# A change to a kernel

A Trainium2 kernel in raw Bass. Each change is traced through the code before it is run; then its result is given, and at the end why.

## The inputs

From the reference program:

~~~python
D_MODEL = 1024
BATCH = 1
SEQ = 256
DEPTH = 2
GRID_W = 64
CTX_LEN = 256
EPS = 1e-6
F32 = jnp.float32
SSD_HEADS = 8
SSD_HEAD_DIM = 64
SSD_INNER = SSD_HEADS * SSD_HEAD_DIM
SSD_GROUPS = 2
SSD_STATE = 128
SSD_CHUNK = 128
SSD_CONV = 3
SSD_GN = SSD_GROUPS * SSD_STATE
SSD_XB = SSD_INNER + SSD_GN
SSD_CONV_DIM = SSD_XB + SSD_GN
ATTN_HEADS = 8
ATTN_KV_HEADS = 2
ATTN_HEAD_DIM = 64
ATTN_Q_PER_KV = ATTN_HEADS // ATTN_KV_HEADS
ATTN_INNER = ATTN_HEADS * ATTN_HEAD_DIM
ATTN_KV_INNER = ATTN_KV_HEADS * ATTN_HEAD_DIM
ATTN_BLOCK = 128
ATTN_SCALE = ATTN_HEAD_DIM ** -0.5
ROPE_THETA = 10000.0
ROPE_AXIS_DIM = ATTN_HEAD_DIM // 2
HY_WIDTH = 512
HY_CONV = 3
HY_BANDS = 16
HY_EMB = 1 + 2 * HY_BANDS
HY_HIDDEN = 64
HY_FAST_DECAY_PCT = 0.3
HY_SLOW_DECAY_PCT = 1.5
HY_TARGET = 1e-2
D_MIX = SSD_INNER + ATTN_INNER + HY_WIDTH
D_FF = ((8 * D_MODEL // 3 + 255) // 256) * 256
N_MOD = 6
OFF_K = 0
OFF_V = OFF_K + ATTN_KV_INNER
OFF_XB = OFF_V + ATTN_KV_INNER
~~~

The reference program's inputs, by name, type and shape:

~~~text
x: float32 [1, 256, 1024]
c: float32 [1, 1024]
ctx: float32 [1, 256, 1024]
c_ctx: float32 [1024]
w_mod: float32 [2, 1024, 6144]
b_mod: float32 [2, 6144]
norm1_g: float32 [2, 1024]
w_in: float32 [2, 1024, 3856]
ssd_conv_w: float32 [2, 3, 1024]
ssd_conv_b: float32 [2, 1024]
ssd_a_log: float32 [2, 2, 8]
ssd_dt_bias: float32 [2, 2, 8]
ssd_d: float32 [2, 8]
ssd_norm_g: float32 [2, 512]
q_norm_g: float32 [2, 64]
k_norm_g: float32 [2, 64]
attn_norm_g: float32 [2, 512]
hy_conv_w: float32 [2, 3, 1536]
hy_conv_b: float32 [2, 1536]
hy_w1: float32 [2, 33, 64]
hy_b1: float32 [2, 64]
hy_freq: float32 [2, 64]
hy_w2: float32 [2, 64, 64]
hy_b2: float32 [2, 64]
hy_w3: float32 [2, 64, 1024]
hy_bias: float32 [2, 512]
hy_norm_g: float32 [2, 512]
w_out: float32 [2, 1536, 1024]
norm2_g: float32 [2, 1024]
w_gu: float32 [2, 1024, 5632]
w_down: float32 [2, 2816, 1024]
final_g: float32 [1024]
~~~

## The kernel

This version passes the check below. Parts that the changes do not touch are left out, as marked.

~~~python
import numpy as np
import concourse.bass as bass
from concourse import mybir
from contextlib import ExitStack
F32 = mybir.dt.float32
F32R = mybir.dt.float32r
ACT = mybir.ActivationFunctionType
ALU = mybir.AluOpType
AX_X = mybir.AxisListType.X
P = 128
D = 1024
L = 256
T = 2 * L
DEPTH = 2
KD = D // P
EPS = 1e-6
HEADS, HD = 8, 64
QKW = (HEADS + 2) * HD
GN = 256
NFREQ = 4
DFF = 2816
MODB = 6 * KD
CW = 256
OFF_K, OFF_XB, OFF_DT, OFF_C, OFF_Q, OFF_Z, OFF_HY = 0, 256, 1024, 1040, 1296, 1808, 2320
V_BMOD, V_N1, V_N2, V_SSDG, V_ATTG, V_HYG, V_SCB, V_HCB, V_FIN = 0, 48, 56, 64, 68, 72, 76, 84, 96
NA = 104
V_SCW, V_HCW, V_C, V_CC = NA, NA + 24, NA + 60, NA + 68
NB = 76
NV = NA + NB
W_IN = ([("xbc", OFF_XB + CW * i, i) for i in range(3)] + [("xbc", OFF_C, 3)]
# ... lines 31 to 33 left out
FFN = [(0, 6), (6, 5)]
STAGES = [("in", 15, 15), ("out", 8, 4), ("gu0", 12, 12), ("down0", 8, 4), ("gu1", 10, 10), ("down1", 8, 4)]
def plan():
    at, g, q = {}, 0, 0
    for l in range(DEPTH):
        for name, chunks, pairs in STAGES:
            at[l, name] = (g, q)
            g, q = g + chunks, q + pairs
    return at
PLAN = plan()
LAST_CHUNK = PLAN[DEPTH - 1, "down1"][0] + 7
HALF = 4 * CW
SMALL_LOADS = 48
CONV_CHUNKS = sum(kind in ("xbc", "hy") for kind, _, _ in W_IN)
CONV_BANK = (5, 6, 7, 0)
MODS = DEPTH * MODB // 2
MODS_BEFORE, MODS_IN = 11, 15
PV_BEFORE = (0, 8 * T // P)
def ffn_at(l, part):
    return l * sum(n for _, n in FFN) + sum(n for _, n in FFN[:part])
def constants():
# ... lines 55 to 80 left out
    row, col = np.repeat(np.arange(L // 64), 64).astype(f4), np.tile(np.arange(64), L // 64).astype(f4)
# ... lines 82 to 86 left out
def backbone(nc, x, c, ctx_in, c_ctx, w_mod, b_mod, norm1_g, w_in, ssd_conv_w, ssd_conv_b, ssd_a_log,
# ... lines 88 to 90 left out
    with ExitStack() as stack:
        base = (nc.sbuf_base + 63) // 64 * 64
        KB = 1024
        def at(name, kb, shape, dt=F32):
            return nc.alloc_sbuf_tensor_at(name, [P] + shape, dt, offset=base + int(kb * KB))
        def sem(name):
            return stack.enter_context(nc.semaphore(name))
        xT = at("xT", 0, [KD, T])
# ... lines 99 to 105 left out
        spec = at("spec", 172, [5, 512])
# ... lines 107 to 113 left out
        vecT = at("vecT", 198, [DEPTH, NV])
        modv = at("modv", 199.5, [DEPTH, MODB, 2])
        amod = at("amod", 200.25, [DEPTH, 2, KD, 2])
        qkg = at("qkg", 200.5, [DEPTH, 2, HD])
        wdt = at("wdt", 201.5, [8, 16])
        wdt_hi, wdt_lo = at("wdt_hi", 202, [8, 16], F32R), at("wdt_lo", 202.5, [8, 16], F32R)
        bc16 = at("bc16", 203, [DEPTH, 3, 16])
        cact = at("cact", 203.5, [KD, 2])
        hyc = at("hyc", 203.625, [4])
        (dtr, dab, dmx, dt, adt, cs, ncs, tot, wst, ecs, etot) = (
            at(n, 203.75 + 0.25 * i, [4, 16]) for i, n in enumerate(
                ("dtr", "dab", "dmx", "dt", "adt", "cs", "ncs", "tot", "wst", "ecs", "etot")))
        st4 = at("st4", 206.5, [4])
        sm = at("sm", 206.5625, [3, 16])
        rs40 = at("rs40", 206.8125, [4, 10])
        eps1 = at("eps1", 207, [1])
        t_w1, t_w2, t_w3 = at("t_w1", 48, [HD]), at("t_w2", 48.25, [HD]), at("t_w3", 48.5, [D])
        t_arg, t_k, t_h = at("t_arg", 52.5, [L]), at("t_k", 53.5, [L]), at("t_h", 54.5, [2, L])
        t_filt = at("t_filt", 57, [2, D])
        t_feats, t_decay = at("t_feats", 72, [L]), at("t_decay", 73, [2, 512])
        t_sum, t_diff = at("t_sum", 77, [2, 512]), at("t_diff", 81, [2, 512])
        t_hyb = at("t_hyb", 85, [512])
        sqr, hf = at("sqr", 48, [2, T]), at("hf", 52, [2, T])
        hm, rstd = at("hm", 56, [2, T]), at("rstd", 60, [T])
        lnt = at("lnt", 62, [T])
        x_nat = at("x_nat", 16, [4, D])
        stag = at("stag", 32, [DEPTH, 2, P])
        y_nat = at("y_nat", 16, [2, D])
# ... lines 142 to 164 left out
        ps = stack.enter_context(nc.psum_tensor("ps", [P, 8, 512], F32))
        MOD, STAT = 4, 5
        ident, ones, trif, trib = (c_sq[:, i, :] for i in range(4))
# ... lines 168 to 173 left out
        mod_done = sem("mod_done")
        consts_full, x_full, small_full, hyw_full = sem("consts_full"), sem("x_full"), sem("small_full"), sem("hyw_full")
        wdt_full, wdt_hi_done, wdt_split = sem("wdt_full"), sem("wdt_hi_done"), sem("wdt_split")
        out_stored = sem("out_stored")
        conv_init = sem("conv_init")
        ffn_hi, ffn_lo = sem("ffn_hi"), sem("ffn_lo")
        reached = {e: sem(f"{e}_reached") for e in ("pe", "act", "dve")}
        S = {name: sem(name) for name in (
            "x_transposed", "xT_ready", "vec_transposed", "cact_ready",
            "filt_psum", "arg_ready", "sine_ready", "taps_ready", "spectra_psum",
            "squares", "square_summed", "rstd_ready", "hm_ready", "h_hi_ready", "h_ready", "dt_psum",
            "dt_abs", "softplus_tail", "adt_ready", "cums_psum", "decays_arg", "xs_transposed", "xsn_ready",
            "bnat_ready", "g_cst_psum", "g_cst_ready", "cum_rows", "diff_ready", "decay_exp", "mt_ready",
            "y_head_done", "state_ready", "yoff_psum", "xw_ready", "state_psum", "y_gated", "y_rms", "y_normed",
            "feat_psum", "f_hi_ready",
            "head_ss", "head_rms", "heads_ready", "heads_transposed", "qkT_ready", "scores", "row_max",
# ... lines 190 to 193 left out
        class Program:
            def __init__(self, eng, me):
                self.eng, self.me = eng, me
                self.made, self.seen, self.points = {}, {}, 0
            def sig(self, ins, name):
                self.made[name] = self.made.get(name, 0) + 1
                ins.then_inc(S[name], 1)
            def after(self, name, k=1):
                self.seen[name] = self.seen.get(name, 0) + k
                self.eng.wait_ge(S[name], self.seen[name])
            def own(self, name):
                self.eng.wait_ge(S[name], self.made[name])
            def link(self, ins):
                self.sig(ins, f"{self.me}_link")
            def settle(self):
                self.own(f"{self.me}_link")
            def chain(self, ins):
                self.link(ins)
                self.settle()
            def barrier(self):
                self.points += 1
                self.eng.drain().then_inc(reached[self.me], 1)
                for e in ("pe", "act", "dve"):
                    if e != self.me:
                        self.eng.wait_ge(reached[e], self.points)
        def tokens(l):
            return T if l == 0 else L
        def tile_orders(d):
            return (2, 3, 0, 1) if d == 0 else (3, 2, 1, 0)
        def per_head(src, t, d):
            return src[:, t, 8 * d:8 * d + 8].unsqueeze(2).to_broadcast([P, 8, HD])
        def heads(ap):
            return ap.rearrange("p (h d) -> p h d", d=HD)
        block = stack.enter_context(nc.Block())
        @block.sync
        def _(sp):
            sp.dma_start(x_nat[:, 0:2, :], x[0].rearrange("(t p) d -> p t d", p=P)).then_inc(x_full, 16)
            sp.dma_start(x_nat[:, 2:4, :], ctx_in[0].rearrange("(t p) d -> p t d", p=P)).then_inc(x_full, 16)
            for dst, src in ((c_sq, k_sq), (c_fwd, k_fwd), (c_inv, k_inv), (c_rope, k_rope)):
                sp.dma_start(dst[:], src).then_inc(consts_full, 16)
            def load_mod(m, i=0):
                if m >= 2:
                    sp.wait_ge(mod_done, i * 2 + (m - 1))
                src = w_mod[m // 24].rearrange("(k p) n -> p k n", p=P)
                sp.dma_start(m_raw[:, m % 2, :].rearrange("p (k n) -> p k n", n=CW),
                             src[:, :, bass.ds(i * (2 * CW) + (m % 24) * CW, CW)]).then_inc(m_full[m % 2], 16)
            def load_w(g, src, nk, step=0):
                if g >= 2:
                    sp.wait_ge(w_lo_pool, step + (g - 1))
                    sp.wait_ge(w_lo_dve, step + (g - 1))
                sp.dma_start(w_raw[:, g % 2, 0:nk * CW].rearrange("p (k n) -> p k n", n=CW), src)\
                    .then_inc(w_full[g % 2], 16)
            def load_small(l):
                for dst, src in ((t_w1[0:33, :], hy_w1[l]), (t_w2[0:64, :], hy_w2[l]), (t_w3[0:64, :], hy_w3[l]),
                                 (hyc[0:64, 0:1], hy_b1[l].rearrange("(p o) -> p o", o=1)),
                                 (hyc[0:64, 1:2], hy_freq[l].rearrange("(p o) -> p o", o=1)),
                                 (hyc[0:64, 2:3], hy_b2[l].rearrange("(p o) -> p o", o=1)),
                                 (t_hyb[0:1, :], hy_bias[l].rearrange("(o n) -> o n", o=1)),
                                 (t_feats[0:33, :], k_feats), (t_decay[:], k_decay)):
                    sp.dma_start(dst, src).then_inc(hyw_full, 16)
                sp.dma_start(wdt[:], w_in[l].rearrange("(k p) n -> p k n", p=P)[:, :, OFF_DT:OFF_DT + 16])\
                    .then_inc(wdt_full, 16)
            def load_in(l, j):
                load_w(PLAN[l, "in"][0] + j, w_in[l].rearrange("(k p) n -> p k n", p=P)[:, :, W_IN[j][1]:W_IN[j][1] + CW], 8)
            for l in range(DEPTH):
                if l == 1:
                    load_in(1, 0)
                    load_in(1, 1)
                    for e in ("pe", "act", "dve"):
                        sp.wait_ge(reached[e], 8)
                load_small(l)
                if l == 0:
                    load_in(0, 0)
                    load_in(0, 1)
                    for m in range(MODS_BEFORE + 1):
                        load_mod(m)
                for j in range(2, len(W_IN)):
# ... lines 271 to 280 left out
                for part, (c0, n) in enumerate(FFN):
# ... lines 282 to 291 left out
                    with sp.Fori(0, 2) as i:
                        for j in range(4):
                            k0 = 2 * c0 + n * (j % 2)
                            load_w(g + j, src[:, k0:k0 + n, bass.ds(i * (2 * CW) + (j // 2) * CW, CW)], n, i * 4)
            sp.wait_ge(S["y_nat_ready"], 1)
            sp.dma_start(out[0].rearrange("(t p) d -> p t d", p=P), y_nat[:]).then_inc(out_stored, 16)
            sp.wait_ge(out_stored, 16)
        @block.gpsimd
        def _(pool):
            def split(g, step=0):
                pool.wait_ge(w_hi_done, step * 2 + (2 * g + 1))
                nc.gpsimd.tensor_tensor(w_lo[:, g % 2, 0:HALF], w_raw[:, g % 2, 0:HALF],
                                        w_hi[:, g % 2, 0:HALF].bitcast(F32), ALU.subtract).then_inc(w_lo_pool, 1)
            for l in range(DEPTH):
                pool.wait_ge(wdt_full, 16 * (l + 1))
                nc.gpsimd.tensor_copy(wdt_hi[:], wdt[:]).then_inc(wdt_hi_done, 1)
                pool.wait_ge(wdt_hi_done, l + 1)
                nc.gpsimd.tensor_tensor(wdt_lo[:], wdt[:], wdt_hi[:].bitcast(F32), ALU.subtract).then_inc(wdt_split, 1)
                g = PLAN[l, "in"][0]
                for j in range(len(W_IN)):
# ... lines 312 to 318 left out
        def _(pe):
# ... lines 320 to 322 left out
            def mod_step(m, step, i=0):
                j, k = step // KD, step % KD
                if step == 0:
                    pe.wait_ge(m_full[m % 2], i * 16 + 16 * (m // 2 + 1))
                last = mm(ps[:, MOD, bass.ds(i * 8 + (4 * m + 2 * j), 2)], m_raw[:, m % 2, k * CW + j * P:k * CW + (j + 1) * P],
                          cact[:, k, :], start=(k == 0), stop=(k == KD - 1))
                if step == 2 * KD - 1:
                    last.then_inc(mod_done, 1)
            def mods(first, chunks):
                for m in range(first, first + chunks):
                    for step in range(2 * KD):
                        mod_step(m, step)
            def product(g, q, first, final, nk, k0, n, hi, lo, step=0, half=0, token_tiles=None, mod=None):
                pe.wait_ge(w_lo_pool, step + (g + 1))
                pe.wait_ge(w_lo_dve, step + (g + 1))
                if first and q >= 2:
                    pe.wait_ge(pair_free[q % 2], half + q // 2)
                b, s = 2 * (q % 2), g % 2
                if token_tiles is None:
# ... lines 342 to 364 left out
            def project(l, stage, nk, n):
                g0, q0 = PLAN[l, stage]
                with pe.Fori(0, 2) as i:
                    for j in range(4):
                        product(g0 + j, q0 + j // 2, j % 2 == 0, j % 2 == 1, nk, nk * (j % 2), n, f_hi, f_lo,
                                step=i * 4, half=i)
            def stats(n):
                for k in range(KD):
                    p.after("squares")
                    p.sig(mm(ps[:, STAT, 0:n], ones, sqr[:, k % 2, 0:n], start=(k == 0), stop=(k == KD - 1)), "square_summed")
            def to_features(nat, tiles):
                for f in range(4):
                    for t in range(tiles):
                        last = transpose(ps[:, f, t * P:(t + 1) * P], nat[:, t, f * P:(f + 1) * P], ident)
                    p.sig(last, "feat_psum")
            pe.wait_ge(consts_full, 64)
            pe.wait_ge(x_full, 32)
            for k in range(KD):
                if k >= 4:
                    p.after("xT_ready")
                for t in range(4):
                    last = transpose(ps[:, k % 4, t * P:(t + 1) * P], x_nat[:, t, k * P:(k + 1) * P], ident)
                p.sig(last, "x_transposed")
            pe.wait_ge(small_full, 16 * SMALL_LOADS)
            for l in range(DEPTH):
                transpose(ps[:, 6, l * NV:l * NV + NA], stag[0:NA, l, 0, :], ident[0:NA, 0:NA])
                last = transpose(ps[:, 6, l * NV + NA:(l + 1) * NV], stag[0:NB, l, 1, :], ident[0:NB, 0:NB])
            p.sig(last, "vec_transposed")
            p.after("cact_ready")
            for l in range(DEPTH):
                n = tokens(l)
                tiles = n // P
                p.barrier()
                pe.wait_ge(hyw_full, 16 * 9 * (l + 1))
                p.sig(mm(ps[0:64, 6, 0:L], t_w1[0:33, :], t_feats[0:33, :], start=True, stop=True), "filt_psum")
                if l == 0:
                    mods(0, 2)
                p.after("sine_ready")
                p.sig(mm(ps[0:64, 7, 0:L], t_w2[0:64, :], t_h[0:64, 0, :], start=True, stop=True), "filt_psum")
                if l == 0:
                    mods(2, 2)
                p.after("sine_ready")
                for t in range(2):
                    for j in range(2):
                        last = mm(ps[:, 2 * t + j, :], t_h[0:64, 1, t * P:(t + 1) * P], t_w3[0:64, j * 512:(j + 1) * 512],
                                  start=True, stop=True)
                p.sig(last, "filt_psum")
                if l == 0:
                    mods(4, 4)
                p.after("taps_ready")
                for b, col, src in ((0, 0, t_sum), (1, P, t_sum), (2, 4 * P, t_diff), (3, 3 * P, t_diff), (6, 5 * P, t_sum)):
                    for t in range(2):
                        last = mm(ps[:, b, :], c_fwd[:, t, col:col + P], src[:, t, :], start=(t == 0), stop=(t == 1))
                p.sig(last, "spectra_psum")
                p.barrier()
                stats(T)
                pe.wait_ge(wdt_split, l + 1)
                for t in range(4):
                    for k in range(KD):
                        if t == 0:
                            if l == 0 and k < MODS_BEFORE - 8:
                                mods(8 + k, 1)
                            p.after("h_ready")
                        tok, o = slice(t * P, (t + 1) * P), ps[:, 6, t * 16:(t + 1) * 16]
# ... lines 429 to 561 left out
                for part, (c0, cnt) in enumerate(FFN):
# ... lines 563 to 567 left out
                    m += 2 * cnt
                    pe.wait_ge(ffn_lo, ffn_at(l, part) + cnt)
                    project(l, f"down{part}", cnt, n)
                p.barrier()
# ... lines 572 to 576 left out
                p.sig(last, "y_fin_psum")
        @block.scalar
        def _(act):
            A = nc.scalar.activation
            p = Program(act, "act")
            loads = []
            for l in range(DEPTH):
                for row, v, cnt in ((V_BMOD, b_mod[l], 48), (V_N1, norm1_g[l], 8), (V_N2, norm2_g[l], 8),
                                    (V_SSDG, ssd_norm_g[l], 4), (V_ATTG, attn_norm_g[l], 4), (V_HYG, hy_norm_g[l], 4),
                                    (V_SCB, ssd_conv_b[l], 8), (V_HCB, hy_conv_b[l], 12), (V_FIN, final_g, 8)):
                    loads.append((stag[row:row + cnt, l, 0, :], v.rearrange("(j p) -> j p", p=P)))
                for row, v, cnt in ((V_SCW, ssd_conv_w[l], 24), (V_HCW, hy_conv_w[l], 36)):
                    for w in range(3):
                        loads.append((stag[row - NA + w * cnt // 3:row - NA + (w + 1) * cnt // 3, l, 1, :],
                                      v[w].rearrange("(j p) -> j p", p=P)))
                for row, v in ((V_C, c[0]), (V_CC, c_ctx)):
                    loads.append((stag[row - NA:row - NA + 8, l, 1, :], v.rearrange("(j p) -> j p", p=P)))
                for dst, v, cnt in ((bc16[:, l, 0, 0:8], ssd_dt_bias[l, 0], 8), (bc16[:, l, 0, 8:16], ssd_dt_bias[l, 1], 8),
                                    (bc16[:, l, 1, 0:8], ssd_a_log[l, 0], 8), (bc16[:, l, 1, 8:16], ssd_a_log[l, 1], 8),
                                    (bc16[:, l, 2, 0:8], ssd_d[l], 8), (qkg[:, l, 0, :], q_norm_g[l], HD),
                                    (qkg[:, l, 1, :], k_norm_g[l], HD)):
                    loads.append((dst, v.rearrange("(o h) -> o h", o=1).to_broadcast([P, cnt])))
            assert len(loads) == SMALL_LOADS, len(loads)
            for dst, src in loads:
                act.dma_start(dst, src).then_inc(small_full, 16)
            def norm(n, src):
                for k in range(KD):
                    if k >= 2:
                        p.after("square_summed")
                    p.sig(A(sqr[:, k % 2, 0:n], src[:, k, 0:n], ACT.Square), "squares")
                p.after("square_summed", 2)
                p.chain(A(lnt[:, 0:n], ps[:, STAT, 0:n], ACT.Ln, scale=1.0 / D, bias=eps1[:, 0:1]))
                p.sig(A(rstd[:, 0:n], lnt[:, 0:n], ACT.Exp, scale=-0.5), "rstd_ready")
            def round_h(n):
                for k in range(KD):
                    p.after("hm_ready")
                    p.sig(A(h_hi[:, k, 0:n], hm[:, k % 2, 0:n], ACT.Copy), "h_hi_ready")
            def round_features(l, blk0, gcol, n):
                for f in range(4):
                    p.after("feat_psum")
                    p.sig(A(f_hi[:, blk0 + f, 0:n], ps[:, f, 0:n], ACT.Identity, scale=vecT[:, l, gcol + f:gcol + f + 1]), "f_hi_ready")
            def token_rms(nat, scratch, tiles, name):
                for t in range(tiles):
                    p.chain(A(scratch, nat[:, t, :], ACT.Square, accum_out=st4[:, t:t + 1]))
                p.chain(A(st4[:, 0:tiles], st4[:, 0:tiles], ACT.Ln, scale=1.0 / 512, bias=eps1[:, 0:1]))
                p.sig(A(st4[:, 0:tiles], st4[:, 0:tiles], ACT.Exp, scale=-0.5), name)
            def round_w(g, step=0, half=0):
                act.wait_ge(w_full[g % 2], half * 16 + 16 * (g // 2 + 1))
                if g >= 2:
                    act.wait_ge(w_used, step + (g - 1))
                for a in (0, HALF):
                    A(w_hi[:, g % 2, a:a + HALF], w_raw[:, g % 2, a:a + HALF], ACT.Copy).then_inc(w_hi_done, 1)
            for k in range(KD):
                p.after("x_transposed")
                p.sig(A(xT[:, k, :], ps[:, k % 4, :], ACT.Copy), "xT_ready")
            p.after("vec_transposed")
            p.link(A(vecT[:].rearrange("p l v -> p (l v)"), ps[:, 6, 0:DEPTH * NV], ACT.Copy))
            act.wait_ge(small_full, 16 * SMALL_LOADS)
            for l in range(DEPTH):
                p.link(A(bc16[:, l, 1, :], bc16[:, l, 1, :], ACT.Exp))
            p.settle()
            A(cact[:, :, 0], vecT[:, 0, V_C:V_C + 8], ACT.Silu)
            p.sig(A(cact[:, :, 1], vecT[:, 0, V_CC:V_CC + 8], ACT.Silu), "cact_ready")
            for l in range(DEPTH):
                n = tokens(l)
                tiles = n // P
                p.barrier()
                for i in range(2):
                    p.after("arg_ready")
                    p.sig(A(t_h[0:64, i, :], t_arg[0:64, :], ACT.Sin), "sine_ready")
                p.barrier()
                if l == 0:
                    round_w(0)
                    round_w(1)
                norm(T, xT)
                round_h(T)
                g0, q0 = PLAN[l, "in"]
                waiting = None
                for j, (kind, col, idx) in enumerate(W_IN):
                    g, q = g0 + j, q0 + j
                    b = 2 * (q % 2)
                    round_w(g + 2)
                    if kind in ("xbc", "hy"):
                        act.wait_ge(w_used, g + 1)
                        for jj in range(2):
                            blk = 2 * idx + jj
# ... lines 663 to 669 left out
                            A(dst, ps[:, b + jj, 0:wide], ACT.Identity, scale=vecT[:, l, wc:wc + 1],
                              bias=vecT[:, l, bc:bc + 1]).then_inc(conv_init, 1)
                    if waiting is not None:
                        wq, wi, ww = waiting
                        act.wait_ge(pair_free[wq % 2], wq // 2 + 1)
                        p.link(A(xbc[:, 2 * wi:2 * wi + 2, 0:ww], xbc[:, 2 * wi:2 * wi + 2, 0:ww], ACT.Silu))
                    waiting = (q, idx, T if idx < 3 else n) if kind == "xbc" else None
                    if kind == "z":
                        act.wait_ge(w_used, g + 1)
                        for bb in range(tiles // 2):
                            last = A(zs[:, 2 * bb:2 * bb + 2, idx * CW:(idx + 1) * CW],
# ... lines 681 to 742 left out
                def round_stage(stage):
                    g0 = PLAN[l, stage][0]
                    last = l == DEPTH - 1 and stage == "down1"
                    with act.Fori(0, 1 if last else 2) as i:
                        for j in range(4):
                            round_w(g0 + j + 2, i * 4, i * 2)
                    if last:
                        for j in range(4, 6):
                            round_w(g0 + j + 2)
# ... lines 752 to 755 left out
                for part, (c0, cnt) in enumerate(FFN):
                    g0, q0 = PLAN[l, f"gu{part}"]
                    bg = 2 * (q0 % 2)
                    with act.Fori(0, cnt) as i:
                        round_w(g0 + 2, i * 2, i)
                        A(gate[:, :, 0:n], ps[:, bg:bg + 2, 0:n], ACT.Silu).then_inc(pair_free[q0 % 2], 1)
                        round_w(g0 + 3, i * 2, i)
                        act.wait_ge(pair_free[(q0 + 1) % 2], i + ((q0 + 1) // 2 + 1))
                        A(f_hi[:, bass.ds(i * 2, 2), 0:n], hidden[:, :, 0:n], ACT.Copy).then_inc(ffn_hi, 1)
                    round_stage(f"down{part}")
                p.barrier()
            norm(L, xT)
        @block.vector
        def _(dve):
            V = nc.vector
            TT, TS, STT = V.tensor_tensor, V.tensor_scalar, V.scalar_tensor_tensor
            p = Program(dve, "dve")
            def modulated(l, which, n):
                p.after("rstd_ready")
                def rest(k):
                    p.after("h_hi_ready")
                    p.sig(TT(h_lo[:, k, 0:n], hm[:, k % 2, 0:n], h_hi[:, k, 0:n].bitcast(F32), ALU.subtract), "h_ready")
                for k in range(KD):
                    if k >= 2:
                        rest(k - 2)
                        p.own("h_ready")
                    p.chain(TT(hf[:, k % 2, 0:n], xT[:, k, 0:n], rstd[:, 0:n], ALU.mult))
                    for s in range(n // L):
                        ins = TS(hm[:, k % 2, s * L:(s + 1) * L], hf[:, k % 2, s * L:(s + 1) * L],
                                 amod[:, l, which, k, s:s + 1], modv[:, l, 24 * which + k, s:s + 1], ALU.mult, ALU.add)
                    p.sig(ins, "hm_ready")
                rest(KD - 2)
                rest(KD - 1)
            def split_w(g, step=0):
                dve.wait_ge(w_hi_done, step * 2 + (2 * g + 2))
                TT(w_lo[:, g % 2, HALF:2 * HALF], w_raw[:, g % 2, HALF:2 * HALF],
                   w_hi[:, g % 2, HALF:2 * HALF].bitcast(F32), ALU.subtract).then_inc(w_lo_dve, 1)
            def split_features(l, blk0, gcol, n):
                for f in range(4):
                    p.after("feat_psum")
                    p.after("f_hi_ready")
                    STT(out=f_lo[:, blk0 + f, 0:n], in0=ps[:, f, 0:n], scalar=vecT[:, l, gcol + f:gcol + f + 1],
                        in1=f_hi[:, blk0 + f, 0:n].bitcast(F32), op0=ALU.mult, op1=ALU.subtract)
            def read_mod(l, b0, b1):
                o = l * 2 * MODB
                src = ps[:, MOD, o:o + 2 * MODB].rearrange("p (b s) -> p b s", s=2)
                for s in range(2):
                    p.link(TT(modv[:, l, b0:b1, s], src[:, b0:b1, s], vecT[:, l, V_BMOD + b0:V_BMOD + b1], ALU.add))
                p.settle()
            def scale_mod(l, which):
                for s in range(2):
                    p.link(STT(out=amod[:, l, which, :, s], in0=modv[:, l, 24 * which + 8:24 * which + 16, s], scalar=1.0,
                               in1=vecT[:, l, V_N1 + 8 * which:V_N1 + 8 * which + 8], op0=ALU.add, op1=ALU.mult))
                p.settle()
            def residual(l, stage, gate_blk, n):
                g0, q0 = PLAN[l, stage]
                def two_pairs(i, splits):
                    for pr in range(2):
                        q = q0 + pr
                        b = 2 * (q % 2)
                        if splits > 2 * pr:
                            split_w(g0 + 2 * pr + 2, i * 4)
                        dve.wait_ge(w_used, i * 4 + (g0 + 2 * pr + 2))
                        for jj in range(2):
                            blk = 2 * pr + jj
                            for s in range(n // L):
                                res = xT[:, bass.ds(i * 4 + blk, 1), s * L:(s + 1) * L].rearrange("p o n -> p (o n)")
                                ins = STT(out=res, in0=ps[:, b + jj, s * L:(s + 1) * L],
                                          scalar=modv[:, l, bass.ds(i * 4 + (blk + gate_blk), 1), s:s + 1].rearrange("p o s -> p (o s)"),
                                          in1=res, op0=ALU.mult, op1=ALU.add)
                        ins.then_inc(pair_free[q % 2], 1)
                        if splits > 2 * pr:
                            split_w(g0 + 2 * pr + 3, i * 4)
                last = g0 + 7 == LAST_CHUNK
                with dve.Fori(0, 1 if last else 2) as i:
                    two_pairs(i, 4)
                if last:
                    two_pairs(1, 2)
            V.memset(eps1[:, 0:1], EPS)
            p.after("cact_ready")
            for l in range(DEPTH):
                p.link(TS(bc16[:, l, 1, :], bc16[:, l, 1, :], -1.0, None, ALU.mult))
                p.link(TS(qkg[:, l, 0, :], qkg[:, l, 0, :], HD ** -0.5, None, ALU.mult))
            p.settle()
            for l in range(DEPTH):
                n = tokens(l)
                tiles = n // P
                p.barrier()
                for i in range(2):
                    p.after("filt_psum")
                    p.chain(TS(t_arg[0:64, :], ps[0:64, 6 + i, 0:L], hyc[0:64, 2 * i:2 * i + 1], hyc[0:64, 1:2], ALU.add, ALU.mult))
                    p.chain(TS(t_k[0:64, :], t_arg[0:64, :], 0.15915494309189535, 12582912.0, ALU.mult, ALU.add))
                    p.chain(TS(t_k[0:64, :], t_k[0:64, :], 12582912.0, None, ALU.subtract))
                    for part in (6.28125, 1.9350051879882812e-03, 3.0199159819567e-07):
                        p.chain(STT(out=t_arg[0:64, :], in0=t_k[0:64, :], scalar=-part, in1=t_arg[0:64, :], op0=ALU.mult, op1=ALU.add))
                    p.sig(TS(t_arg[0:64, :], t_arg[0:64, :], 3.1415925, -3.1415925, ALU.min, ALU.max), "arg_ready")
                p.after("filt_psum")
                for t in range(2):
                    for j in range(2):
                        p.link(TT(t_filt[:, t, j * 512:(j + 1) * 512], ps[:, 2 * t + j, :], t_decay[:, t, :], ALU.mult))
                p.settle()
                p.chain(V.memset(t_filt[0:1, 0, 512:1024], 0.0))
                p.link(TT(t_sum[:], t_filt[:, :, 0:512], t_filt[:, :, 512:1024], ALU.add))
                p.link(TT(t_diff[:], t_filt[:, :, 0:512], t_filt[:, :, 512:1024], ALU.subtract))
                p.settle()
                p.sig(TT(t_sum[0:1, 0, :], t_sum[0:1, 0, :], t_hyb[0:1, :], ALU.add), "taps_ready")
                p.after("spectra_psum")
                V.tensor_copy(spec[:, 0:4, :], ps[:, 0:4, :])
                V.tensor_copy(spec[:, 4, :], ps[:, 6, :])
                if l == 0:
                    dve.wait_ge(mod_done, 8)
                    read_mod(0, 0, 16)
                    scale_mod(0, 0)
                else:
                    dve.wait_ge(mod_done, MODS)
                    read_mod(1, 0, MODB)
                    scale_mod(1, 0)
                    scale_mod(1, 1)
                p.barrier()
                if l == 0:
                    split_w(0)
                    split_w(1)
                modulated(l, 0, T)
                p.after("dt_psum")
                p.link(TT(dtr[:], ps[:, 6, 0:64].rearrange("p (t i) -> p t i", i=16),
                          bc16[:, l, 0:1, :].to_broadcast([P, 4, 16]), ALU.add))
                g0, q0 = PLAN[l, "in"]
                blocks = l * 2 * CONV_CHUNKS
                for j, (kind, col, idx) in enumerate(W_IN):
# ... lines 885 to 887 left out
                    if kind in ("xbc", "hy"):
# ... lines 889 to 896 left out
                        for d3, p3, w0, w2 in cols:
                            blocks += 1
                            dve.wait_ge(conv_init, blocks)
                            p.link(STT(out=d3[:, :, 1:L], in0=p3[:, :, 0:L - 1], scalar=vecT[:, l, w0:w0 + 1],
                                       in1=d3[:, :, 1:L], op0=ALU.mult, op1=ALU.add))
# ... lines 902 to 906 left out
                        if kind == "hy" and 2 <= idx < 4:
                            dve.wait_ge(pair_free[q % 2], q // 2 + 1)
                            s = slice(2 * (idx - 2), 2 * (idx - 2) + 2)
                            TT(hyv[:, s, 0:n], hyv[:, s, 0:n], x1[:, s, 0:n], ALU.mult)
                    elif kind in ("kv", "q"):
                        dve.wait_ge(w_used, g + 1)
                        for bb in range(2 if kind == "kv" else tiles // 2):
                            src = ps[:, b + bb, :].rearrange("p (t n) -> p t n", t=2)
# ... lines 915 to 1134 left out
_INS = ["x", "c", "ctx", "c_ctx", "w_mod", "b_mod", "norm1_g", "w_in", "ssd_conv_w", "ssd_conv_b", "ssd_a_log",
# ... lines 1136 to 1138 left out
_CONSTS = ["sq", "fwd", "inv", "feats", "decay", "rope"]
def kernel(**inputs):
# ... lines 1141 to 1145 left out
    for name, a in [(n, inputs[n]) for n in _INS] + [(f"const_{n}", tables[n].astype(np.float32)) for n in _CONSTS]:
        a = np.ascontiguousarray(a)
        arrays[f"in_{name}_dram"] = a
        args.append(nc.dram_tensor(f"in_{name}_dram", a.shape, mybir.dt.from_np(a.dtype), kind="ExternalInput").ap())
    args.append(nc.dram_tensor("out_0_dram", (1, L, D), F32, kind="ExternalOutput").ap())
# ... lines 1151 to 1154 left out
~~~

## The check

Each version is built for the chip and then run in the instruction-level simulator with its race detector on. The run must end, and the outputs must be finite and agree with the reference within bounds. A version can fail by a data race, a semaphore race, a deadlock, NaN or inf, wrong values, a read of memory that it has not written, or a refusal by the build. The simulator fills memory that was never written with NaN and refuses most reads of bytes that still belong to an earlier tile.

## Change 1, to the kernel above

~~~diff
--- before.py
+++ after.py
@@ -43,7 +43,7 @@
 PLAN = plan()
 LAST_CHUNK = PLAN[DEPTH - 1, "down1"][0] + 7
 HALF = 4 * CW
-SMALL_LOADS = 48
+SMALL_LOADS = 18
 CONV_CHUNKS = sum(kind in ("xbc", "hy") for kind, _, _ in W_IN)
 CONV_BANK = (5, 6, 7, 0)
 MODS = DEPTH * MODB // 2
@@ -127,12 +127,11 @@
         sm = at("sm", 206.5625, [3, 16])
         rs40 = at("rs40", 206.8125, [4, 10])
         eps1 = at("eps1", 207, [1])
-        t_w1, t_w2, t_w3 = at("t_w1", 48, [HD]), at("t_w2", 48.25, [HD]), at("t_w3", 48.5, [D])
-        t_arg, t_k, t_h = at("t_arg", 52.5, [L]), at("t_k", 53.5, [L]), at("t_h", 54.5, [2, L])
-        t_filt = at("t_filt", 57, [2, D])
-        t_feats, t_decay = at("t_feats", 72, [L]), at("t_decay", 73, [2, 512])
-        t_sum, t_diff = at("t_sum", 77, [2, 512]), at("t_diff", 81, [2, 512])
-        t_hyb = at("t_hyb", 85, [512])
+        t_w3, t_decay, t_hyb = at("t_w3", 168, [D]), at("t_decay", 172, [2, 512]), at("t_hyb", 176, [512])
+        t_w1, t_w2, t_feats = at("t_w1", 182, [HD]), at("t_w2", 182.25, [HD]), at("t_feats", 182.5, [L])
+        t_arg, t_k, t_h = at("t_arg", 64, [L]), at("t_k", 65, [L]), at("t_h", 66, [2, L])
+        t_filt = at("t_filt", 68, [2, D])
+        t_sum, t_diff = at("t_sum", 76, [2, 512]), at("t_diff", 80, [2, 512])
         sqr, hf = at("sqr", 48, [2, T]), at("hf", 52, [2, T])
         hm, rstd = at("hm", 56, [2, T]), at("rstd", 60, [T])
         lnt = at("lnt", 62, [T])
@@ -180,7 +179,7 @@
         reached = {e: sem(f"{e}_reached") for e in ("pe", "act", "dve")}
         S = {name: sem(name) for name in (
             "x_transposed", "xT_ready", "vec_transposed", "cact_ready",
-            "filt_psum", "arg_ready", "sine_ready", "taps_ready", "spectra_psum",
+            "eps_ready", "filt_psum", "spec_ready", "arg_ready", "sine_ready", "taps_ready", "spectra_psum",
             "squares", "square_summed", "rstd_ready", "hm_ready", "h_hi_ready", "h_ready", "dt_psum",
             "dt_abs", "softplus_tail", "adt_ready", "cums_psum", "decays_arg", "xs_transposed", "xsn_ready",
             "bnat_ready", "g_cst_psum", "g_cst_ready", "cum_rows", "diff_ready", "decay_exp", "mt_ready",
@@ -257,11 +256,12 @@
                 load_w(PLAN[l, "in"][0] + j, w_in[l].rearrange("(k p) n -> p k n", p=P)[:, :, W_IN[j][1]:W_IN[j][1] + CW], 8)
             for l in range(DEPTH):
                 if l == 1:
+                    for e in ("pe", "act", "dve"):
+                        sp.wait_ge(reached[e], 4)
+                load_small(l)
+                if l == 1:
                     load_in(1, 0)
                     load_in(1, 1)
-                    for e in ("pe", "act", "dve"):
-                        sp.wait_ge(reached[e], 8)
-                load_small(l)
                 if l == 0:
                     load_in(0, 0)
                     load_in(0, 1)
@@ -385,24 +385,22 @@
                 for t in range(4):
                     last = transpose(ps[:, k % 4, t * P:(t + 1) * P], x_nat[:, t, k * P:(k + 1) * P], ident)
                 p.sig(last, "x_transposed")
-            pe.wait_ge(small_full, 16 * SMALL_LOADS)
-            for l in range(DEPTH):
-                transpose(ps[:, 6, l * NV:l * NV + NA], stag[0:NA, l, 0, :], ident[0:NA, 0:NA])
-                last = transpose(ps[:, 6, l * NV + NA:(l + 1) * NV], stag[0:NB, l, 1, :], ident[0:NB, 0:NB])
-            p.sig(last, "vec_transposed")
-            p.after("cact_ready")
             for l in range(DEPTH):
                 n = tokens(l)
                 tiles = n // P
-                p.barrier()
                 pe.wait_ge(hyw_full, 16 * 9 * (l + 1))
                 p.sig(mm(ps[0:64, 6, 0:L], t_w1[0:33, :], t_feats[0:33, :], start=True, stop=True), "filt_psum")
-                if l == 0:
-                    mods(0, 2)
+                stats(T)
                 p.after("sine_ready")
                 p.sig(mm(ps[0:64, 7, 0:L], t_w2[0:64, :], t_h[0:64, 0, :], start=True, stop=True), "filt_psum")
                 if l == 0:
-                    mods(2, 2)
+                    pe.wait_ge(small_full, 16 * SMALL_LOADS)
+                    for i in range(DEPTH):
+                        transpose(ps[:, 6, i * NV:i * NV + NA], stag[0:NA, i, 0, :], ident[0:NA, 0:NA])
+                        last = transpose(ps[:, 6, i * NV + NA:(i + 1) * NV], stag[0:NB, i, 1, :], ident[0:NB, 0:NB])
+                    p.sig(last, "vec_transposed")
+                    p.after("cact_ready")
+                    mods(0, 4)
                 p.after("sine_ready")
                 for t in range(2):
                     for j in range(2):
@@ -416,9 +414,8 @@
                     for t in range(2):
                         last = mm(ps[:, b, :], c_fwd[:, t, col:col + P], src[:, t, :], start=(t == 0), stop=(t == 1))
                 p.sig(last, "spectra_psum")
-                p.barrier()
-                stats(T)
                 pe.wait_ge(wdt_split, l + 1)
+                p.after("spec_ready")
                 for t in range(4):
                     for k in range(KD):
                         if t == 0:
@@ -580,22 +577,19 @@
             A = nc.scalar.activation
             p = Program(act, "act")
             loads = []
-            for l in range(DEPTH):
-                for row, v, cnt in ((V_BMOD, b_mod[l], 48), (V_N1, norm1_g[l], 8), (V_N2, norm2_g[l], 8),
-                                    (V_SSDG, ssd_norm_g[l], 4), (V_ATTG, attn_norm_g[l], 4), (V_HYG, hy_norm_g[l], 4),
-                                    (V_SCB, ssd_conv_b[l], 8), (V_HCB, hy_conv_b[l], 12), (V_FIN, final_g, 8)):
-                    loads.append((stag[row:row + cnt, l, 0, :], v.rearrange("(j p) -> j p", p=P)))
-                for row, v, cnt in ((V_SCW, ssd_conv_w[l], 24), (V_HCW, hy_conv_w[l], 36)):
-                    for w in range(3):
-                        loads.append((stag[row - NA + w * cnt // 3:row - NA + (w + 1) * cnt // 3, l, 1, :],
-                                      v[w].rearrange("(j p) -> j p", p=P)))
-                for row, v in ((V_C, c[0]), (V_CC, c_ctx)):
-                    loads.append((stag[row - NA:row - NA + 8, l, 1, :], v.rearrange("(j p) -> j p", p=P)))
-                for dst, v, cnt in ((bc16[:, l, 0, 0:8], ssd_dt_bias[l, 0], 8), (bc16[:, l, 0, 8:16], ssd_dt_bias[l, 1], 8),
-                                    (bc16[:, l, 1, 0:8], ssd_a_log[l, 0], 8), (bc16[:, l, 1, 8:16], ssd_a_log[l, 1], 8),
-                                    (bc16[:, l, 2, 0:8], ssd_d[l], 8), (qkg[:, l, 0, :], q_norm_g[l], HD),
-                                    (qkg[:, l, 1, :], k_norm_g[l], HD)):
-                    loads.append((dst, v.rearrange("(o h) -> o h", o=1).to_broadcast([P, cnt])))
+            for row, v, cnt in ((V_BMOD, b_mod, 48), (V_N1, norm1_g, 8), (V_N2, norm2_g, 8), (V_SSDG, ssd_norm_g, 4),
+                                (V_ATTG, attn_norm_g, 4), (V_HYG, hy_norm_g, 4), (V_SCB, ssd_conv_b, 8),
+                                (V_HCB, hy_conv_b, 12)):
+                loads.append((stag[row:row + cnt, :, 0, :], v.rearrange("l (j p) -> j l p", p=P)))
+            for row, v, cnt in ((V_SCW, ssd_conv_w, 24), (V_HCW, hy_conv_w, 36)):
+                loads.append((stag[row - NA:row - NA + cnt, :, 1, :], v.rearrange("l w (j p) -> (w j) l p", p=P)))
+            for row, v, half in ((V_FIN, final_g, 0), (V_C - NA, c[0], 1), (V_CC - NA, c_ctx, 1)):
+                loads.append((stag[row:row + 8, :, half, :],
+                              v.rearrange("(j o p) -> j o p", o=1, p=P).to_broadcast([8, DEPTH, P])))
+            for dst, v, cnt in ((bc16[:, :, 0, :], ssd_dt_bias.rearrange("l d h -> l (d h)"), 16),
+                                (bc16[:, :, 1, :], ssd_a_log.rearrange("l d h -> l (d h)"), 16),
+                                (bc16[:, :, 2, 0:8], ssd_d, 8), (qkg[:, :, 0, :], q_norm_g, HD), (qkg[:, :, 1, :], k_norm_g, HD)):
+                loads.append((dst, v.rearrange("(o l) h -> o l h", o=1).to_broadcast([P, DEPTH, cnt])))
             assert len(loads) == SMALL_LOADS, len(loads)
             for dst, src in loads:
                 act.dma_start(dst, src).then_inc(small_full, 16)
@@ -607,10 +601,13 @@
                 p.after("square_summed", 2)
                 p.chain(A(lnt[:, 0:n], ps[:, STAT, 0:n], ACT.Ln, scale=1.0 / D, bias=eps1[:, 0:1]))
                 p.sig(A(rstd[:, 0:n], lnt[:, 0:n], ACT.Exp, scale=-0.5), "rstd_ready")
-            def round_h(n):
-                for k in range(KD):
+            def round_h(n, k0=0, k1=KD):
+                for k in range(k0, k1):
                     p.after("hm_ready")
                     p.sig(A(h_hi[:, k, 0:n], hm[:, k % 2, 0:n], ACT.Copy), "h_hi_ready")
+            def sine(i):
+                p.after("arg_ready")
+                p.sig(A(t_h[0:64, i, :], t_arg[0:64, :], ACT.Sin), "sine_ready")
             def round_features(l, blk0, gcol, n):
                 for f in range(4):
                     p.after("feat_psum")
@@ -626,30 +623,31 @@
                     act.wait_ge(w_used, step + (g - 1))
                 for a in (0, HALF):
                     A(w_hi[:, g % 2, a:a + HALF], w_raw[:, g % 2, a:a + HALF], ACT.Copy).then_inc(w_hi_done, 1)
+            p.after("eps_ready")
             for k in range(KD):
                 p.after("x_transposed")
                 p.sig(A(xT[:, k, :], ps[:, k % 4, :], ACT.Copy), "xT_ready")
-            p.after("vec_transposed")
-            p.link(A(vecT[:].rearrange("p l v -> p (l v)"), ps[:, 6, 0:DEPTH * NV], ACT.Copy))
-            act.wait_ge(small_full, 16 * SMALL_LOADS)
-            for l in range(DEPTH):
-                p.link(A(bc16[:, l, 1, :], bc16[:, l, 1, :], ACT.Exp))
-            p.settle()
-            A(cact[:, :, 0], vecT[:, 0, V_C:V_C + 8], ACT.Silu)
-            p.sig(A(cact[:, :, 1], vecT[:, 0, V_CC:V_CC + 8], ACT.Silu), "cact_ready")
             for l in range(DEPTH):
                 n = tokens(l)
                 tiles = n // P
-                p.barrier()
-                for i in range(2):
-                    p.after("arg_ready")
-                    p.sig(A(t_h[0:64, i, :], t_arg[0:64, :], ACT.Sin), "sine_ready")
-                p.barrier()
+                norm(T, xT)
+                sine(0)
                 if l == 0:
+                    p.after("vec_transposed")
+                    p.link(A(vecT[:].rearrange("p l v -> p (l v)"), ps[:, 6, 0:DEPTH * NV], ACT.Copy))
+                    act.wait_ge(small_full, 16 * SMALL_LOADS)
+                    p.link(A(bc16[:, :, 1, :], bc16[:, :, 1, :], ACT.Exp))
+                    p.settle()
+                    A(cact[:, :, 0], vecT[:, 0, V_C:V_C + 8], ACT.Silu)
+                    p.sig(A(cact[:, :, 1], vecT[:, 0, V_CC:V_CC + 8], ACT.Silu), "cact_ready")
+                    sine(1)
                     round_w(0)
                     round_w(1)
-                norm(T, xT)
-                round_h(T)
+                    round_h(T)
+                else:
+                    round_h(T, 0, 2)
+                    sine(1)
+                    round_h(T, 2)
                 g0, q0 = PLAN[l, "in"]
                 waiting = None
                 for j, (kind, col, idx) in enumerate(W_IN):
@@ -770,12 +768,13 @@
             V = nc.vector
             TT, TS, STT = V.tensor_tensor, V.tensor_scalar, V.scalar_tensor_tensor
             p = Program(dve, "dve")
-            def modulated(l, which, n):
-                p.after("rstd_ready")
+            def modulated(l, which, n, k0=0, k1=KD):
+                if k0 == 0:
+                    p.after("rstd_ready")
                 def rest(k):
                     p.after("h_hi_ready")
                     p.sig(TT(h_lo[:, k, 0:n], hm[:, k % 2, 0:n], h_hi[:, k, 0:n].bitcast(F32), ALU.subtract), "h_ready")
-                for k in range(KD):
+                for k in range(k0, k1):
                     if k >= 2:
                         rest(k - 2)
                         p.own("h_ready")
@@ -784,8 +783,9 @@
                         ins = TS(hm[:, k % 2, s * L:(s + 1) * L], hf[:, k % 2, s * L:(s + 1) * L],
                                  amod[:, l, which, k, s:s + 1], modv[:, l, 24 * which + k, s:s + 1], ALU.mult, ALU.add)
                     p.sig(ins, "hm_ready")
-                rest(KD - 2)
-                rest(KD - 1)
+                if k1 == KD:
+                    rest(KD - 2)
+                    rest(KD - 1)
             def split_w(g, step=0):
                 dve.wait_ge(w_hi_done, step * 2 + (2 * g + 2))
                 TT(w_lo[:, g % 2, HALF:2 * HALF], w_raw[:, g % 2, HALF:2 * HALF],
@@ -831,24 +831,40 @@
                     two_pairs(i, 4)
                 if last:
                     two_pairs(1, 2)
-            V.memset(eps1[:, 0:1], EPS)
-            p.after("cact_ready")
-            for l in range(DEPTH):
-                p.link(TS(bc16[:, l, 1, :], bc16[:, l, 1, :], -1.0, None, ALU.mult))
-                p.link(TS(qkg[:, l, 0, :], qkg[:, l, 0, :], HD ** -0.5, None, ALU.mult))
-            p.settle()
+            p.sig(V.memset(eps1[:, 0:1], EPS), "eps_ready")
+            def argument(l, i):
+                p.after("filt_psum")
+                if i == 1:
+                    dve.wait_ge(S["sine_ready"], 2 * l + 1)
+                p.chain(TS(t_arg[0:64, :], ps[0:64, 6 + i, 0:L], hyc[0:64, 2 * i:2 * i + 1], hyc[0:64, 1:2], ALU.add, ALU.mult))
+                p.chain(TS(t_k[0:64, :], t_arg[0:64, :], 0.15915494309189535, 12582912.0, ALU.mult, ALU.add))
+                p.chain(TS(t_k[0:64, :], t_k[0:64, :], 12582912.0, None, ALU.subtract))
+                for part in (6.28125, 1.9350051879882812e-03, 3.0199159819567e-07):
+                    p.chain(STT(out=t_arg[0:64, :], in0=t_k[0:64, :], scalar=-part, in1=t_arg[0:64, :], op0=ALU.mult, op1=ALU.add))
+                p.sig(TS(t_arg[0:64, :], t_arg[0:64, :], 3.1415925, -3.1415925, ALU.min, ALU.max), "arg_ready")
             for l in range(DEPTH):
                 n = tokens(l)
                 tiles = n // P
-                p.barrier()
-                for i in range(2):
-                    p.after("filt_psum")
-                    p.chain(TS(t_arg[0:64, :], ps[0:64, 6 + i, 0:L], hyc[0:64, 2 * i:2 * i + 1], hyc[0:64, 1:2], ALU.add, ALU.mult))
-                    p.chain(TS(t_k[0:64, :], t_arg[0:64, :], 0.15915494309189535, 12582912.0, ALU.mult, ALU.add))
-                    p.chain(TS(t_k[0:64, :], t_k[0:64, :], 12582912.0, None, ALU.subtract))
-                    for part in (6.28125, 1.9350051879882812e-03, 3.0199159819567e-07):
-                        p.chain(STT(out=t_arg[0:64, :], in0=t_k[0:64, :], scalar=-part, in1=t_arg[0:64, :], op0=ALU.mult, op1=ALU.add))
-                    p.sig(TS(t_arg[0:64, :], t_arg[0:64, :], 3.1415925, -3.1415925, ALU.min, ALU.max), "arg_ready")
+                argument(l, 0)
+                if l == 0:
+                    argument(l, 1)
+                    p.after("cact_ready")
+                    p.link(TS(bc16[:, :, 1, :], bc16[:, :, 1, :], -1.0, None, ALU.mult))
+                    p.link(TS(qkg[:, :, 0, :], qkg[:, :, 0, :], HD ** -0.5, None, ALU.mult))
+                    p.settle()
+                    dve.wait_ge(mod_done, 8)
+                    read_mod(0, 0, 16)
+                    scale_mod(0, 0)
+                    split_w(0)
+                    split_w(1)
+                    modulated(0, 0, T, 0, 2)
+                else:
+                    dve.wait_ge(mod_done, MODS)
+                    read_mod(1, 0, MODB)
+                    scale_mod(1, 0)
+                    scale_mod(1, 1)
+                    modulated(1, 0, T, 0, 2)
+                    argument(l, 1)
                 p.after("filt_psum")
                 for t in range(2):
                     for j in range(2):
@@ -859,23 +875,12 @@
                 p.link(TT(t_diff[:], t_filt[:, :, 0:512], t_filt[:, :, 512:1024], ALU.subtract))
                 p.settle()
                 p.sig(TT(t_sum[0:1, 0, :], t_sum[0:1, 0, :], t_hyb[0:1, :], ALU.add), "taps_ready")
+                p.own("taps_ready")
+                modulated(l, 0, T, 2, 6)
                 p.after("spectra_psum")
                 V.tensor_copy(spec[:, 0:4, :], ps[:, 0:4, :])
-                V.tensor_copy(spec[:, 4, :], ps[:, 6, :])
-                if l == 0:
-                    dve.wait_ge(mod_done, 8)
-                    read_mod(0, 0, 16)
-                    scale_mod(0, 0)
-                else:
-                    dve.wait_ge(mod_done, MODS)
-                    read_mod(1, 0, MODB)
-                    scale_mod(1, 0)
-                    scale_mod(1, 1)
-                p.barrier()
-                if l == 0:
-                    split_w(0)
-                    split_w(1)
-                modulated(l, 0, T)
+                p.sig(V.tensor_copy(spec[:, 4, :], ps[:, 6, :]), "spec_ready")
+                modulated(l, 0, T, 6)
                 p.after("dt_psum")
                 p.link(TT(dtr[:], ps[:, 6, 0:64].rearrange("p (t i) -> p t i", i=16),
                           bc16[:, l, 0:1, :].to_broadcast([P, 4, 16]), ALU.add))
~~~

### Trace

1. Hunks in order.
- `SMALL_LOADS` 48 → 18.
- `t_*` buffers move: 168–172 (`t_w3`), 172–178 (`t_decay`, `t_hyb`), 182–183.5, and 64–84 KB.
- New semaphores `eps_ready`, `spec_ready`.
- SP at l=1: waits `reached` 4 instead of 8, then `load_small`, then `load_in`.
- PE: both early barriers go; `stats(T)` follows the first filter product; vector transposes into bank 6 move inside layer 0; `mods(0, 4)`; a wait on `spec_ready`.
- ACT: merged loads; `sine(i)`; ranged `round_h`; `norm` comes first.
- DVE: `argument`, ranged `modulated`, `read_mod` earlier, `spec_ready` signalled.

2. Load count and rows. 8 + 2 + 3 + 5 = 18, matching the assert and the waits for 288. Half 0 rows: 48+8+8+4+4+4+8+12 = 96, plus `V_FIN` 8 = 104 = `NA`. Half 1: 24+36+8+8 = 76 = `NB`. `"l w (j p) -> (w j) l p"` merges w (stride J·128) with j (stride 128), giving row w·J+j, the old row. Destination `stag[row:row+cnt, :, 0, :]` is [cnt, 2, 128], partitions in dim 0 only, as the Trainium skill's SBUF page demands. `bc16[:, :, 0, :]` is [P,2,16] against an [l, (d h)] broadcast. The repeats are in sources, not destinations. Closed.

3. Buffer overlap, printed names. `sqr` 48–52, `hf` 52–56, `hm` 56–60, `rstd` 60–62, `lnt` 62–64; `t_arg` 64, `t_k` 65, `t_h` 66–68, `t_filt` 68–76, `t_sum` 76–80, `t_diff` 80–84. Disjoint, so the norm can run beside the filter. `spec` is 172–182 and covers `t_decay` and `t_hyb`. Is it written too early? `t_decay` is read before `p.settle()`, `t_hyb` before `p.own("taps_ready")`, and the `spec` copies come later on the same engine. `t_w3` (168–172) and `t_w1` (182) touch neither end of `spec`. Other owners of 168–172 and 182–183.5 are in left-out lines.

4. ACT start. `eps1` is now ordered by `eps_ready`, made by the memset itself. Does Square read an unfinished `xT`, the draining barrier being gone? PE passed `xT_ready` 4 before making `x_transposed` 8, so slices 0–3 are complete. Slice 4 is read after `square_summed` 3, which needs Square 2 complete; the copies of slices 4–7 were issued before it on ScalarE, which the skill's PSUM page calls strict FIFO. Queue order is not itself completion, but the signal of Square 2 covers earlier work of that pipe, just as `cact_ready` on the second Silu covers the first. Closed by `p.after("square_summed")`.

5. Layer 0 counts. PE: filter product 0 into bank 6 (`filt_psum` 1), eight stats products in bank 5. ACT consumes 6 then 2 of `square_summed`, reads bank 5, makes `rstd_ready`, then `sine(0)`. DVE: `argument(0, 0)` needs only `filt_psum` 1. PE takes `sine_ready` 1, writes bank 7 (`filt_psum` 2), transposes into bank 6. Was bank 6 read out? `arg_ready` 1 follows that DVE read and precedes `sine_ready` 1. DVE now reads bank 7 while ACT reads bank 6: different banks. No conflict.

6. Layer 0 deadlock question. ACT: vectors, `cact_ready`, `sine(1)`, which needs `arg_ready` 2. DVE makes it in `argument(0, 1)` before `p.after("cact_ready")`. PE: `mods(0, 4)`, `sine_ready` 2, product into banks 0–3, `mods(4, 4)`, giving `mod_done` 8. DVE's `wait_ge(mod_done, 8)` precedes its filter read, and PE reaches 8 without `taps_ready`. SP's `load_mod(m)` needs `mod_done` m−1, at most 6 for m=7. No cycle. `split_w(0)` and `split_w(1)` need `w_hi_done` 2 and 4, which ACT gives straight after `sine(1)`.

7. Bank 4. `read_mod` reads it after `mod_done` 8. Could PE start chunk 8 meanwhile? PE stands at `p.after("taps_ready")`, which DVE makes later. Then `mods(8 + k, 1)` runs behind `spec_ready`. Closed.

8. `modulated` in pieces. k=0,1; then 2–5 with `rest(0)`–`rest(3)`; then 6,7 with `rest(4)`–`rest(7)`. Eight `hm_ready`, eight `h_ready`; `rstd_ready` taken once. k=2 overwrites `hm[0]` after `h_hi_ready` and `p.own("h_ready")`. `h_lo` is written only after `cact_ready`, so `stag` has been read even if they share bytes. `x_nat` is past its last transpose before any `round_h`.

9. Banks 0–3 and 6 around spectra. PE writes spectra after `taps_ready`; DVE settled its reads of banks 0–3, and ACT's vector copy of bank 6 preceded `cact_ready`. The dt products write bank 6 after `spec_ready`, carried by the last `spec` copy, with the 0–3 copy in front of it. Banks 0–3 are then free for `product`.

10. `t_arg` reuse. `argument(l, 1)` waits `sine_ready` 2l+1: 1, then 3. Only ACT increments it. `argument(1, 0)` overwrites bytes read in layer 0, with end-of-layer barriers between.

11. Layer 1. ACT: norm, `sine(0)`, `round_h` 0–1, `sine(1)`, `round_h` 2–7. DVE: `argument(1, 0)`, wait for `MODS` = 48, `read_mod`, `modulated` 0–1, `argument(1, 1)`, filter, `modulated` 2–5. `hm_ready` 0–1 comes before `sine(1)` is needed; `sine(1)` comes before `filt_psum` 3 of that layer. No cycle. While DVE reads bank 4, PE uses banks 5–7.

12. SP at l=1. Old wait 8 was the layer's end; two barriers fewer make that end 6 and 4 lies before it. ACT in `down1` rounds chunks of layer 1, so `load_in(1, 0)` must come before the layer ends; a wait for 4 permits that. `hyc` and the weights were last read early in layer 0; `t_decay` lands in `spec`, whose reader is left out, but SP gets there only after queuing the `down1` chunks, far behind the mixer. The nine `hyw_full` loads still match 144 and 288.

13. Weighing. Every removed barrier has a replacement in printed lines. The riskiest new access is the bank 6 dt write beside the `spec` copy, closed by `p.after("spec_ready")`. What remains is hidden tenants of 168–172 and 182–183.5 KB and the position of barrier 4. The forecast is a pass.

Verdict before the run: it passes the check (chance of passing: 83 in 100).

### Result

The version passed the check.

## Why change 1 passed

A near version failed with a data race:

~~~text
RaceCondition: Single-core race (core 0)
READ(eps1_92) without proper synchronization with prior op WRITE(eps1_92) which is DVE instruction #1, but this READ is only synchronized with DVE instructions through #0.
Prior Instruction I-7528 : DVE Memset out=[dt.float32@eps1_92_set:[[1, 128], [1, 1]]] mode=Const constant=897988541 
Current Instruction I-6366 : ACT Activation wait:S[square_summed]>=8 out=[dt.float32@lnt_109_set:[[512, 128], [1, 512]]] in=[dt.float32@ps_set+2560:[[4096, 128], [1, 512]], dt.float32@eps1_92_set:[[1, 128], [1, 1]], 0.0009765625, 0] func=ActivationFunctionType.Ln  update:S[act_link]++1
~~~

From that version to this one:

~~~diff
--- before.py
+++ after.py
@@ -180,5 +180,5 @@
         S = {name: sem(name) for name in (
             "x_transposed", "xT_ready", "vec_transposed", "cact_ready",
-            "filt_psum", "spec_ready", "arg_ready", "sine_ready", "taps_ready", "spectra_psum",
+            "eps_ready", "filt_psum", "spec_ready", "arg_ready", "sine_ready", "taps_ready", "spectra_psum",
             "squares", "square_summed", "rstd_ready", "hm_ready", "h_hi_ready", "h_ready", "dt_psum",
             "dt_abs", "softplus_tail", "adt_ready", "cums_psum", "decays_arg", "xs_transposed", "xsn_ready",
@@ -624,4 +624,5 @@
                 for a in (0, HALF):
                     A(w_hi[:, g % 2, a:a + HALF], w_raw[:, g % 2, a:a + HALF], ACT.Copy).then_inc(w_hi_done, 1)
+            p.after("eps_ready")
             for k in range(KD):
                 p.after("x_transposed")
@@ -831,9 +832,9 @@
                 if last:
                     two_pairs(1, 2)
-            V.memset(eps1[:, 0:1], EPS)
-            def argument(i):
+            p.sig(V.memset(eps1[:, 0:1], EPS), "eps_ready")
+            def argument(l, i):
                 p.after("filt_psum")
                 if i == 1:
-                    p.after("sine_ready")
+                    dve.wait_ge(S["sine_ready"], 2 * l + 1)
                 p.chain(TS(t_arg[0:64, :], ps[0:64, 6 + i, 0:L], hyc[0:64, 2 * i:2 * i + 1], hyc[0:64, 1:2], ALU.add, ALU.mult))
                 p.chain(TS(t_k[0:64, :], t_arg[0:64, :], 0.15915494309189535, 12582912.0, ALU.mult, ALU.add))
@@ -845,7 +846,7 @@
                 n = tokens(l)
                 tiles = n // P
-                argument(0)
+                argument(l, 0)
                 if l == 0:
-                    argument(1)
+                    argument(l, 1)
                     p.after("cact_ready")
                     p.link(TS(bc16[:, :, 1, :], bc16[:, :, 1, :], -1.0, None, ALU.mult))
@@ -864,5 +865,5 @@
                     scale_mod(1, 1)
                     modulated(1, 0, T, 0, 2)
-                    argument(1)
+                    argument(l, 1)
                 p.after("filt_psum")
                 for t in range(2):
~~~

The easiest place to break was the bias `eps1[:, 0:1]` of the `ACT.Ln` in `norm`. In the earlier passing kernel, DVE issued `V.memset(eps1[:, 0:1], EPS)`, and both engines met in `p.barrier()` before the first `norm(T, xT)`; that barrier's `self.eng.drain()` carried the write across. The change removes the early barriers and runs `norm` first on ACT. Up to the first Ln, ACT otherwise waits only on `x_transposed` and `square_summed`, both made by PE, and PE's path there takes nothing from DVE.

The near version lacked the new signal. Its message names the pair: DVE Memset I-7528 and ACT Activation I-6366, waiting on `square_summed` >= 8, synchronised with DVE only through #0. Here `p.sig(V.memset(eps1[:, 0:1], EPS), "eps_ready")` and `p.after("eps_ready")` ahead of the `xT` copies supply the edge.

The rule comes from the message and the code: a read on another engine needs a semaphore path from the write's completion. The Trainium skill's architecture page agrees that engines synchronise only through semaphores. The direct wait `2 * l + 1` in `argument` is satisfied through PE as well, since the second filter product follows `sine_ready` 1 or 3. Whether the near version's `p.after("sine_ready")` would have failed is not run.

On a chip. No chip run of this version is shown, and a pass in the simulator leaves that open.

The trace in hindsight. The forecast was right. Step 4 decided it: it ties `eps1` to `eps_ready`, "made by the memset itself", the edge that the near version lacked. Recounted: 18 loads give 288; half 0 has 104 rows and half 1 has 76; `sine_ready` is awaited at 1 and 3; `spec` covers 172–182 KB. Step 12 rested on left-out lines for "Old wait 8 was the layer's end", for where barrier 4 stands and for the last reader of `spec`. Step 3 left open other tenants of 168–172 and 182–183.5 KB. The pass settles these doubts for the simulator only. Step 13 ranked the bank 6 write as riskiest; the `eps1` edge was the one a near version had missed.

To carry over. When an early barrier is removed or a consumer is moved ahead of it, list the one-time setup writes, such as a memset constant used as an activation bias, and find for each a semaphore path from that write to its first read on another engine.
